# A change to a kernel

A Trainium2 kernel in raw Bass. Each change is traced through the code before it is run; then its result is given, and at the end why.

## The inputs

From the reference program:

~~~python
D_MODEL = 1024
BATCH = 1
SEQ = 1024
DEPTH = 2
DEC_BATCH = 8
DEC_SEQ = 4
PAST_LEN = 8192
PAGE_SIZE = 128
MIX_WIDTH = D_MODEL
MLA_DIM = MIX_WIDTH // 2
RWKV_DIM = MIX_WIDTH // 4
CONV_DIM = MIX_WIDTH - MLA_DIM - RWKV_DIM
MLA_HEADS = 8
MLA_V_DIM = MLA_DIM // MLA_HEADS
MLA_NOPE_DIM = 64
MLA_ROPE_DIM = 32
MLA_Q_RANK = 192
MLA_KV_RANK = 128
ROPE_THETA = 10000.0
ATTN_SCALE = (MLA_NOPE_DIM + MLA_ROPE_DIM) ** -0.5
Q_BLOCK = 128
RWKV_HEAD_DIM = 64
RWKV_HEADS = RWKV_DIM // RWKV_HEAD_DIM
DECAY_LORA = 64
ICLR_LORA = 64
GATE_LORA = 128
GN_EPS = 64e-5
CONV_WIDTH = 3
MLA_PROJ = MLA_Q_RANK + MLA_KV_RANK + MLA_ROPE_DIM
RWKV_PROJ = 3 * RWKV_DIM + DECAY_LORA + ICLR_LORA + GATE_LORA
CONV_PROJ = 3 * CONV_DIM
IN_COLS = MLA_PROJ + RWKV_PROJ + CONV_PROJ
N_GROUPS = 4
EXPERTS_PER_GROUP = 8
N_EXPERTS = N_GROUPS * EXPERTS_PER_GROUP
TOP_K = 2
EXPERT_FF = 256
MOE_BLOCK = 128
ALPHA = (2 * DEPTH) ** 0.25
BETA = (8 * DEPTH) ** -0.25
LN_EPS = 1e-5
RMS_EPS = 1e-6
~~~

The reference program's inputs, by name, type and shape:

~~~text
x_prompt: float32 [1, 1024, 1024]
x_sample: float32 [8, 4, 1024]
cache_ckv: float32 [2, 640, 128, 128]
cache_krope: float32 [2, 640, 128, 32]
state_wkv: float32 [2, 8, 4, 64, 64]
state_shift: float32 [2, 8, 1024]
state_conv: float32 [2, 8, 2, 256]
page_table: int32 [8, 64]
ln_in_g: float32 [1024]
ln_in_b: float32 [1024]
w_in: float32 [2, 1024, 2144]
g_qn: float32 [2, 192]
w_uq: float32 [2, 192, 8, 96]
g_kvn: float32 [2, 128]
w_uk: float32 [2, 128, 8, 64]
w_uv: float32 [2, 128, 8, 64]
mu_shift: float32 [2, 1024]
w0: float32 [2, 256]
w_decay: float32 [2, 64, 256]
a0: float32 [2, 256]
w_iclr: float32 [2, 64, 256]
w_gate_out: float32 [2, 128, 256]
k_k: float32 [2, 256]
k_a: float32 [2, 256]
r_k: float32 [2, 4, 64]
lnx_g: float32 [2, 256]
lnx_b: float32 [2, 256]
conv_w: float32 [2, 3, 256]
w_out: float32 [2, 1024, 1024]
ln1_g: float32 [2, 1024]
ln1_b: float32 [2, 1024]
w_group_router: float32 [2, 1024, 4]
b_group_router: float32 [2, 4]
w_expert_router: float32 [2, 1024, 32]
b_expert_router: float32 [2, 32]
w_exp_gate: float32 [2, 32, 1024, 256]
w_exp_up: float32 [2, 32, 1024, 256]
w_exp_down: float32 [2, 32, 256, 1024]
ln2_g: float32 [2, 1024]
ln2_b: float32 [2, 1024]
~~~

## The kernel

This version passes the check below. Parts that the changes do not touch are left out, as marked.

~~~python
from contextlib import ExitStack
import numpy as np
import concourse.bass as bass
from concourse import mybir
F32 = mybir.dt.float32
I32 = mybir.dt.int32
U32 = mybir.dt.uint32
ACT = mybir.ActivationFunctionType
ALU = mybir.AluOpType
AX = mybir.AxisListType
ds = bass.ds
L, D, P = 2, 1024, 128
SEQ, NB, NT = 1024, 8, 4
NPT = SEQ // P
TILES = NPT + 1
WS = NB * NT
TOK = SEQ + WS
PAGE, NPAGES, POOL = 128, 64, 640
QR, KR, RR = 192, 128, 32
# ... lines 20 to 23 left out
RH = 4
SCALE = (64 + 32) ** -0.5
ALPHA = (2 * L) ** 0.25
NE, FF, BLK = 32, 256, 128
NBLK = -(-TOK * 2 // BLK) - 1 + NE
# ... lines 29 to 33 left out
C_MP, C_MS = 384, 384 + 5 * 128
C_HEAD = C_MS + 5 * 32
C_HSEL = C_HEAD + 128
# ... lines 37 to 47 left out
C_END = C_MH + 1
# ... lines 49 to 51 left out
R_END = 868
# ... lines 53 to 96 left out
class Track:
    START = 256
    def __init__(self, before, stages):
        self.len, self.base, self.steps, at = {}, {}, {}, 0
# ... lines 101 to 107 left out
        self.before = [name for name, _, _ in before]
        self.next = 0
    def at(self, l, stage, i, step):
        k = self.base[stage] + self.steps[stage].index(step) + 1 + self.START
        if stage in self.before:
            return i * self.len[stage] + k if self.len[stage] else k
        return l * self.layer + i * self.len[stage] + (k + self.prologue)
    def begin(self, stage):
        self.stage, self.next = stage, 0
    def mark(self, step):
        assert self.steps[self.stage][self.next] == step, (self.stage, step, self.steps[self.stage][self.next])
        self.next += 1
# ... lines 120 to 130 stand in the diff
    pe_att = ["s0"] + sum([([f"s{h + 1}"] if h + 1 < NH else []) + [f"pt{h}"] + ([f"a{h - 1}"] if h else []) + [f"o{h}"]
                           for h in heads], []) + [f"a{NH - 1}"]
    act_att = sum([[f"p{h}", f"pt{h}", f"o{h}"] for h in heads], [])
    dve_att = ["s0"] + sum([([f"s{h + 1}"] if h + 1 < NH else []) + [f"pt{h}"] for h in heads], []) + ["a"]
    g4 = range(4)
    pe = Track([("init", 1, [])], [
        ("w", 1, ["wc"]), ("mix", NPT, PE_RW + PE_INV + ["u0", "st0", "u1", "st1"] + pe_att + ["mixT"]),
        ("smix", 1, PE_RW + PE_INV + ["u0", "st0"]),
# ... lines 139 to 159 stand in the diff
        def sb(name, shape, dt=F32):
            return ctx.enter_context(nc.sbuf_tensor(name, shape, dt))
        def sem(name):
            return ctx.enter_context(nc.semaphore(name))
        pe_t, act_t, dve_t, pool_t = tracks()
        pe_done, act_done, dve_done, pool_done = sem("pe_done"), sem("act_done"), sem("dve_done"), sem("pool_done")
        consts_in, x_in, ln_in, h_stored = sem("consts_in"), sem("x_in"), sem("ln_in"), sem("h_stored")
        w_in_s, w_out_s, h_in, rows_out, mix_out = sem("w_in_s"), sem("w_out_s"), sem("h_in"), sem("rows_out"), sem("mix_out")
        st_out, pages_in = sem("st_out"), sem("pages_in")
# ... lines 169 to 175 stand in the diff
        ckvs = big[:, 0:64 * KR].rearrange("p (v c) -> p v c", v=64)
        krs = big[:, 8192:8192 + 64 * RR]
        kT = [big[:, 10240 + 512 * b:10752 + 512 * b] for b in range(2)]
        krT4 = [big[:, 11264 + 128 * b:11392 + 128 * b] for b in range(2)]
        pS = big[:, 11520:13568]
        pST = [big[:, 13568 + 512 * b:14080 + 512 * b] for b in range(2)]
        w_out = big[:, 0:8192].rearrange("p (k n) -> p k n", k=8)
# ... lines 183 to 189 stand in the diff
        cst = sb("cst", [P, C_END])
        ident, ones = cst[:, C_ID:C_ID + P], cst[:, C_ONES:C_ONES + P]
        vec, vech = sb("vec", [P, V_END]), sb("vech", [P, 6])
        rows = sb("rows", [P, R_END])
# ... lines 194 to 203 left out
        h_t, hT = sb("h_t", [P, D]), sb("hT", [P, 8, P])
        rowt, ss, tmpr = sb("rowt", [P, MLA]), sb("ss", [P, 4]), sb("tmpr", [P, 256])
        cqT, qlT, qr, qrT = sb("cqT", [P, 2, P]), sb("qlT", [P, 8, P]), sb("qr", [P, 256]), sb("qrT", [RR, 8, P])
        prw = sb("prw", [P, 8 * (P + 1)])
        prv = prw[:, :].rearrange("p (f t) -> p f t", f=8)
        tokm = prw[:, 0:1024].rearrange("p (f t) -> p f t", f=8)
        carry = sb("carry", [P, 8, 1])
        shp = sb("shp", [P, 8, WS])
        xs = hT
        cvp, cvt, cvy = sb("cvp", [P, 2, P + 2]), sb("cvt", [P, 2, P]), sb("cvy", [P, 2, P])
        cvs = sb("cvs", [P, 2 * NB * 6])
        th, sg = sb("th", [64, P]), sb("sg", [P, P])
        tw, ta, lw, l0, l1, e_p, e_n, e_x, kk, kt, bt, at_, rt, t1, t2 = (
# ... lines 217 to 227 left out
        wT, mv, u2, u, yt, yt2 = (sb(n, [P, 256]) for n in "wT mv u2 u yt yt2".split())
        ST = sb("ST", [P, 2, 64])
        stS = sb("stS", [P, NB, 2, 64])
        gn = sb("gn", [P, 16])
# ... lines 232 to 240 left out
        dsel, nsel = sb("dsel", [P, 32]), sb("nsel", [32, 32])
        lg = sb("lg", [P, TILES, 36])
        gates = sb("gates", [P, 2, TILES])
# ... lines 244 to 250 stand in the diff
        pA, pB, pC, pD = (ps[:, 1024 * k:1024 * k + 1024] for k in range(4))
        def v3(t, n, w=P):
            return t[:, 0:n * w].rearrange("p (a b) -> p a b", a=n)
        def bc(t, shape):
            return t.unsqueeze(len(shape) - 1).to_broadcast(shape)
# ... lines 256 to 268 left out
        xd, mixd, ybd, idd = scratch["xd"], scratch["mixd"], scratch["ybd"], scratch["idd"]
        block = ctx.enter_context(nc.Block())
        @block.sync
        def _(sp):
            sp.dma_start(cst[:], a["cst"]).then_inc(consts_in, 16)
# ... lines 274 to 278 left out
            sp.sem_inc(h_stored, 16)
# ... lines 280 to 290 left out
            with sp.Fori(0, L) as l:
# ... lines 292 to 300 left out
                def tile_io(i, n, kind, W):
# ... lines 302 to 310 left out
                    sp.wait_ge(dve_done, dve_t.at(l, kind, i if kind == "mix" else 0, "rows"))
# ... lines 312 to 322 left out
                sp.wait_ge(dve_done, dve_t.at(l, "smix", 0, "idx"))
# ... lines 324 to 327 left out
                sp.dma_start(big[:, 0:8192], a["w_out"][ds(l, 1)].rearrange("l p n -> (l p) n")).then_inc(w_out_s, 16)
# ... lines 329 to 331 left out
                with sp.Fori(0, TILES) as i:
# ... lines 333 to 338 left out
                    sp.dma_start(xd[ds(i * P, P)], o_x).then_inc(x_out, 16)
                sp.dma_start(lnr[:], a["ln2"][ds(l, 1)].to_broadcast([P, 2 * D])).then_inc(w_out_s, 16)
                sp.dma_start(idd[0:CAP], a["zero_ids"]).then_inc(ids_init, 16)
# ... lines 342 to 358 stand in the diff
                    sp.dma_start(y_dram[ds(i * P, P)], c_h).then_inc(h_stored, 16)
            sp.wait_ge(h_stored, 16 * (TILES * (L + 1) + 1))
# ... lines 361 to 363 left out
        def _(pool):
            def rsqrt(x, shape):
                mh = cst[:shape[0], C_MH:C_MH + 1]
                return pool.tensor_tensor(x, x, (bc(mh, shape) if len(shape) == 3 else mh.to_broadcast(shape)), ALU.pow)
            def roots(l, i, kind, W):
                pool_t.begin(kind)
# ... lines 370 to 376 stand in the diff
                pool_t.begin(kind)
                pool.wait_ge(dve_done, dve_t.at(l, kind, i, "v"))
                rsqrt(lnt[:, 2:3], [P, 1]).then_inc(pool_done, pool_t.mark("rstd"))
            pool.sem_inc(pool_done, Track.START)
            with pool.Fori(0, TILES) as i:
                ln_root(0, i, "ln")
            with pool.Fori(0, L) as l:
# ... lines 384 to 386 left out
                with pool.Fori(0, NB) as b:
                    pool.wait_ge(pe_done, pe_t.at(l, "smix", 0, "cv"))
# ... lines 389 to 391 left out
                    pool.sem_inc(pool_holds, 1)
                    for g in range(4):
                        pool.indirect_dma_start(big[:, 2048 * g:2048 * g + 2048], None, a["cache_ckv"],
                                                bass.IndirectOffsetOnAxis(ap=pcur[:, g:g + 1], axis=0)).then_inc(pages_in, 16)
                        pool.indirect_dma_start(krs[:, 512 * g:512 * g + 512], None, a["cache_kr"],
                                                bass.IndirectOffsetOnAxis(ap=pcur[:, g:g + 1], axis=0)).then_inc(pages_in, 16)
                with pool.Fori(0, TILES) as i:
                    ln_root(l, i, "out")
                pool.wait_ge(dve_done, dve_t.at(l, "route", 0, "idx"))
                pool.wait_ge(ids_init, 16 * l + 16)
                pool.sem_inc(pool_holds, 1)
# ... lines 403 to 414 stand in the diff
                    pool.sem_inc(pool_holds, 1)
                    pool.indirect_dma_start(c_a, None, ybd[:], bass.IndirectOffsetOnAxis(ap=gcur[:, 0:1], axis=0)).then_inc(ya_in, 16)
                    pool.indirect_dma_start(c_b, None, ybd[:], bass.IndirectOffsetOnAxis(ap=gcur[:, 1:2], axis=0)).then_inc(ya_in, 16)
                    ln_root(l, i, "comb")
        @block.tensor
        def _(pe):
            def tr(out, in_, w=P):
                return pe.transpose(out, in_, ident[:w, :w])
            def mm(out, lhsT, rhs, start, stop, skip=True):
                return pe.matmul(out, lhsT, rhs, start=start, stop=stop, skip_group_check=skip)
            def hold(needed=True):
                if needed:
                    pe.sem_inc(pe_holds, 1)
            def rwkv_and_projections(l, i, kind, W):
                t = pe_t
                def A(step):
                    return act_t.at(l, kind, i, step)
                def V(step):
                    return dve_t.at(l, kind, i, step)
# ... lines 434 to 441 left out
                m.then_inc(pe_done, t.mark("hT"))
                pe.wait_ge(act_done, A("hT"))
# ... lines 444 to 447 left out
                m.then_inc(pe_done, t.mark("mla"))
# ... lines 449 to 453 left out
                pe.wait_ge(dve_done, V("rows"))
# ... lines 455 to 458 left out
                tr(pA[0:32, 3 * P:3 * P + W], rowt[:W, 320:352], W).then_inc(pe_done, t.mark("mlaT"))
                pe.wait_ge(act_done, A("mlaT"))
# ... lines 461 to 466 left out
                pe.wait_ge(dve_done, V("qr"))
# ... lines 468 to 470 left out
                m.then_inc(pe_done, t.mark("qrT"))
                pe.wait_ge(act_done, A("th"))
                pe.wait_ge(dve_done, V("sg"))
                hold(W < P)
                for f in range(2):
                    mm(pA[:, f * P:f * P + W], wlora[0:64, f * P:f * P + P], th[:, :W], True, True)
                    mm(pA[:, 512 + f * P:512 + f * P + W], wlora[64:128, f * P:f * P + P], xs[64:128, 6, :W], True, True)
                mm(pA[:W, 768:1024], sg[:, :W], wgate[:], True, True).then_inc(pe_done, t.mark("lora"))
                pe.wait_ge(dve_done, V("kk"))
# ... lines 480 to 487 stand in the diff
                for q, src in enumerate((xs[:, 4:6, :], bt, kt, at_)):
                    for f in range(2):
                        tr(pB[:W, (2 * q + f) * P:(2 * q + f + 1) * P], src[:, f, :W])
                for f in range(2):
                    m = mm(pA[:W, 1016 + 2 * f:1018 + 2 * f], t2[:, f, :W], cst[:, C_HSEL:C_HSEL + 2], True, True)
                m.then_inc(pe_done, t.mark("tokm"))
# ... lines 494 to 497 left out
                m.then_inc(pe_done, t.mark("gram"))
                pe.wait_ge(act_done, A("tokm"))
                pe.wait_ge(dve_done, V("gram"))
# ... lines 501 to 503 left out
                m.then_inc(pe_done, t.mark("mv"))
                x, xT = gD, gDT
                for r in range(ROUNDS):
                    if r:
                        pe.wait_ge(act_done, A(f"sq{r - 1}"))
                        pe.wait_ge(dve_done, V(f"sq{r - 1}"))
# ... lines 510 to 514 left out
                    x, xT = (gX, gXT) if r % 2 == 0 else (gD, gDT)
                    pe.wait_ge(act_done, A(f"sq{r}"))
                    pe.wait_ge(dve_done, V(f"sq{r}"))
                    if r:
                        pe.wait_ge(dve_done, V(f"rr{r - 1}"))
# ... lines 520 to 561 left out
            with pe.Fori(0, L) as l:
# ... lines 563 to 569 left out
                with pe.Fori(0, NPT) as i:
                    rwkv_and_projections(l, i, "mix", P)
                    def A(step):
                        return act_t.at(l, "mix", i, step)
                    def V(step):
                        return dve_t.at(l, "mix", i, step)
# ... lines 576 to 647 left out
                with pe.Fori(0, NB) as b:
                    pe_t.begin("satt")
                    n = l * NB + b
                    def A(step):
                        return act_t.at(l, "satt", b, step)
                    def V(step):
                        return dve_t.at(l, "satt", b, step)
# ... lines 655 to 717 left out
                with pe.Fori(0, TILES) as i:
# ... lines 719 to 731 left out
                    m.then_inc(pe_done, pe_t.mark("xT"))
                    pe.wait_ge(act_done, act_t.at(l, "out", i, "xT"))
                    pe.wait_ge(dve_done, dve_t.at(l, "out", i - 1, "lg"))
                    for k in range(8):
                        m = mm(pC[:, 0:36], o_xT[:, k * P:k * P + P], wr[:, k, :], k == 0, k == 7)
                    m.then_inc(pe_done, pe_t.mark("lg"))
                pe_t.begin("route")
# ... lines 739 to 771 stand in the diff
                return act.activation(out, in_, ACT.Copy)
            def rwkv_and_projections(l, i, kind, W):
                t = act_t
                t.begin(kind)
                def Pe(step):
                    return pe_t.at(l, kind, i, step)
                def V(step):
                    return dve_t.at(l, kind, i, step)
                tok = i if kind == "mix" else NPT
                act.wait_ge(pe_done, Pe("hT"))
                cp(hT[:, :, :W], v3(pA, 8)[:, :, :W]).then_inc(act_done, t.mark("hT"))
                act.wait_ge(pe_done, Pe("mla"))
                act.activation(tmpr[:W, 0:QR], pB[:W, 0:QR], ACT.Square, scale=QR ** -0.5, accum_out=ss[:W, 0:1])
                act.activation(sqj[:W, 0:KR], pB[:W, QR:QR + KR], ACT.Square, scale=KR ** -0.5, accum_out=ss[:W, 1:2]).then_inc(act_done, t.mark("ssq"))
                act.wait_ge(pe_done, Pe("rw"))
# ... lines 787 to 791 left out
                cp(prv[:, :, 1:W + 1], v3(pC, 8)[:, :, :W]).then_inc(act_done, t.mark("rwc"))
                act.wait_ge(pe_done, Pe("mlaT"))
# ... lines 794 to 797 left out
                cp(one(kvR[:W, ds(tok, 1), :]), rowt[:W, QR:QR + KR]).then_inc(act_done, t.mark("mlaT"))
                act.wait_ge(pe_done, Pe("q"))
                cp(qlT[:, :, :W], v3(pB, 8)[:, :, :W]).then_inc(act_done, t.mark("q"))
                act.wait_ge(pe_done, Pe("qrT"))
                cp(qrT[:, :, :W], v3(pA, 8)[0:RR, :, :W]).then_inc(act_done, t.mark("qrT"))
                act.wait_ge(dve_done, V("xs"))
# ... lines 804 to 829 left out
            with act.Fori(0, L) as l:
# ... lines 831 to 834 left out
                with act.Fori(0, NPT) as i:
                    rwkv_and_projections(l, i, "mix", P)
                    def Pe(step):
                        return pe_t.at(l, "mix", i, step)
                    def V(step):
                        return dve_t.at(l, "mix", i, step)
# ... lines 841 to 853 left out
                    cp(mixT[:, 0:6, :], v3(pA, 6)).then_inc(act_done, act_t.mark("mixT"))
                rwkv_and_projections(l, 0, "smix", WS)
                with act.Fori(0, NB) as b:
                    act_t.begin("satt")
                    def Pe(step):
                        return pe_t.at(l, "satt", b, step)
                    def V(step):
                        return dve_t.at(l, "satt", b, step)
                    act.wait_ge(pe_done, pe_t.at(l, "satt", b - 1, "pv"))
                    cp(qcur[:].rearrange("p (h t) -> p h t", h=NH), qlT[:, :, ds(NT * b, NT)]).then_inc(act_done, act_t.mark("cur"))
                    for g in range(16):
# ... lines 865 to 867 left out
                        cp(krT4[g % 2], pD[:, 896 * (g % 2):896 * (g % 2) + P]).then_inc(act_done, act_t.mark(name))
                    act.wait_ge(dve_done, V("neg"))
                    act.activation(pS, ps[:, 0:2048], ACT.Exp, bias=sm[:, 2:3], scale=SCALE, accum_out=sm[:, 3:4])
                    act.activation(pn[:], sn[:], ACT.Exp, bias=sm[0:32, 2:3], scale=SCALE, accum_out=sm[0:32, 4:5]).then_inc(act_done, act_t.mark("exp"))
                    act.wait_ge(pe_done, Pe("pnT"))
                    cp(pnT[:], pD[0:32, 736:768]).then_inc(act_done, act_t.mark("pnT"))
                    for g in range(4):
                        act.wait_ge(pe_done, Pe(f"pt{g}"))
                        cp(pST[g % 2], pC[:, 512 * (g % 2):512 * (g % 2) + 512]).then_inc(act_done, act_t.mark(f"pt{g}"))
                act_t.begin("sfin")
                act.wait_ge(pe_done, pe_t.at(l, "sfin", 0, "mixT"))
                cp(mixT[:, 0:6, :WS], v3(pA, 6)[:, :, :WS]).then_inc(act_done, act_t.mark("mixT"))
                with act.Fori(0, TILES) as i:
                    act_t.begin("out")
                    act.wait_ge(pe_done, pe_t.at(l, "out", i, "xT"))
                    cp(o_xT, pA).then_inc(act_done, act_t.mark("xT"))
                act_t.begin("route")
                act.wait_ge(dve_done, dve_t.at(l, "route", 0, "g"))
# ... lines 886 to 908 stand in the diff
                return dve.tensor_tensor(out, x, y, op)
            def layer_norm(l, i, kind, x, out):
# ... lines 911 to 916 left out
                dve.wait_ge(pool_done, pool_t.at(l, kind, i, "rstd"))
# ... lines 918 to 922 left out
            def rwkv_and_projections(l, i, kind, W):
# ... lines 924 to 928 left out
                def Pe(step):
                    return pe_t.at(l, kind, i, step)
                def A(step):
                    return act_t.at(l, kind, i, step)
# ... lines 933 to 939 left out
                dve.tensor_scalar(ss[:W, 2:4], ss[:W, 0:2], 1e-6, None, ALU.add).then_inc(dve_done, t.mark("ssx"))
# ... lines 941 to 990 left out
                tt(mixT[:, 6:8, :W], cvy[:, :, :W], c6[:, 0:2], ALU.mult).then_inc(dve_done, t.mark("conv"))
# ... lines 992 to 1003 left out
                tt(xs[:, :, :W], xs[:, :, :W], cur, ALU.add).then_inc(dve_done, t.mark("xs"))
                dve.wait_ge(act_done, A("th"))
                dve.tensor_scalar(sg[:, :W], sg[:, :W], 0.5, 0.5, ALU.mult, ALU.add).then_inc(dve_done, t.mark("sg"))
# ... lines 1007 to 1009 left out
                tt(t1[:, :, :W], kk[:, :, :W], kk[:, :, :W], ALU.mult).then_inc(dve_done, t.mark("kk"))
                dve.wait_ge(act_done, A("lora"))
# ... lines 1012 to 1020 left out
                    dve.drain()
                    src, k = dst, 2 * k
# ... lines 1023 to 1032 stand in the diff
                tt(bt[:, :, :W], kk[:, :, :W], ta[:, :, :W], ALU.mult)
                dve.drain()
                tt(t1[:, :, :W], t1[:, :, :W], bc(vech[:, 4:6], [P, 2, W]), ALU.add)
                tt(bt[:, :, :W], bt[:, :, :W], e_n[:, :, :W], ALU.mult)
                dve.drain()
                tt(kt[:, :, :W], xk, t1[:, :, :W], ALU.mult)
# ... lines 1039 to 1043 left out
                tt(kt[:, :, :W], kt[:, :, :W], e_n[:, :, :W], ALU.mult).then_inc(dve_done, t.mark("rkv"))
                dve.wait_ge(pe_done, Pe("gram"))
# ... lines 1046 to 1053 left out
                tt(gRT[:W, :, :W], gDT[:W, :, :W], eye, ALU.add).then_inc(dve_done, t.mark("gram"))
                for r in range(ROUNDS):
                    dve.wait_ge(pe_done, Pe(f"sq{r}"))
                    dve.tensor_copy((gXT if r % 2 == 0 else gDT)[:W, :, :W], v3(pC[:, 512:1024], 4)[:W, :, :W]).then_inc(dve_done, t.mark(f"sq{r}"))
                    dve.wait_ge(pe_done, Pe(f"rr{r}"))
                    tt(gR[:W, :, :W], gR[:W, :, :W], v3(pD, 4)[:W, :, :W], ALU.add)
                    tt(gRT[:W, :, :W], gRT[:W, :, :W], v3(pD[:, 512:1024], 4)[:W, :, :W], ALU.add).then_inc(dve_done, t.mark(f"rr{r}"))
                dve.wait_ge(pe_done, Pe("off1"))
                dve.tensor_copy(gDT[:W, :, :W], v3(pC[:, 512:1024], 4)[:W, :, :W]).then_inc(dve_done, t.mark("off1"))
# ... lines 1063 to 1107 left out
            def route(l):
# ... lines 1109 to 1114 left out
                def first(out, vals, best, rev, n):
# ... lines 1116 to 1216 left out
            with dve.Fori(0, L) as l:
# ... lines 1218 to 1227 left out
                    def Pe(step):
                        return pe_t.at(l, "mix", i, step)
                    def A(step):
                        return act_t.at(l, "mix", i, step)
# ... lines 1232 to 1273 left out
                for f in range(2):
                    last = e_p[:, f, :WS].rearrange("p (b t) -> p b t", b=NB)[:, :, NT - 1:NT]
# ... lines 1276 to 1279 left out
                dve.tensor_copy(sm[:, 5:6], ones[:, 0:1]).then_inc(dve_done, dve_t.mark("idx"))
                with dve.Fori(0, NB) as b:
                    dve_t.begin("satt")
                    def Pe(step):
                        return pe_t.at(l, "satt", b, step)
# ... lines 1285 to 1316 left out
                with dve.Fori(0, TILES) as i:
# ... lines 1318 to 1321 left out
                    dve.wait_ge(x_out, 16 * n + 16)
                    dve.wait_ge(w_out_s, 48 * l + 32)
                    dve.scalar_tensor_tensor(o_h, o_h, ALPHA, pB, ALU.mult, ALU.add)
                    dve.drain()
                    layer_norm(l, i, "out", o_h, o_x).then_inc(dve_done, dve_t.mark("x"))
# ... lines 1327 to 1351 stand in the diff
                    dve.wait_ge(xc_in, 16 * n + 16)
                    dve.wait_ge(w_out_s, 48 * l + 48)
# ... lines 1354 to 1360 left out
                    layer_norm(l, i, "comb", c_x, c_h).then_inc(dve_done, dve_t.mark("x"))
def feature_major(v, f):
    return np.moveaxis(v.reshape(v.shape[:-1] + (f, P)), -1, 0)
def layout(I):
    g = {k: np.asarray(v) for k, v in I.items()}
    A = {}
# ... lines 1367 to 1395 left out
    cv = np.zeros((L, P, 2, NB, 6), np.float32)
# ... lines 1397 to 1411 left out
def kernel(**inputs):
# ... lines 1413 to 1418 left out
    scratch = {n: nc.dram_tensor(n, s, t).ap() for n, s, t in
# ... lines 1420 to 1439 left out
~~~

## The check

Each version is built for the chip and then run in the instruction-level simulator with its race detector on. The run must end, and the outputs must be finite and agree with the reference within bounds. A version can fail by a data race, a semaphore race, a deadlock, NaN or inf, wrong values, a read of memory that it has not written, or a refusal by the build. The simulator fills memory that was never written with NaN and refuses most reads of bytes that still belong to an earlier tile.

## Change 1, to the kernel above

~~~diff
--- before.py
+++ after.py
@@ -120,11 +120,11 @@
         return 1
 ROUNDS = 3
 CH = P // 2
-PE_RW = ["hT", "mla", "rw", "cv", "mlaT", "q", "qrT", "lora", "kks", "tokm", "gram", "mv"]
+PE_RW = ["hT", "mla", "rw", "cv", "mlaT", "q", "qrT", "lora", "kks", "kkb", "tokm", "gram", "mv"]
 PE_INV = [x + str(r) for r in range(ROUNDS) for x in ("sq", "rr")] + ["off1", "off2", "off3", "wt"]
 ACT_RW = ["hT", "ssq", "rwc", "mlaT", "q", "qrT", "th", "lora", "exps", "tokm", "mv"]
 ACT_INV = ["sq" + str(r) for r in range(ROUNDS)] + ["off1", "off2", "wt"]
-DVE_RW = ["ssx", "rows", "qr", "conv", "xs", "sg", "kk", "logs", "kkx", "rkv", "gram"]
+DVE_RW = ["ssx", "rows", "qr", "conv", "xs", "sg", "kk", "logs", "kkx", "kkr", "rkv", "gram"]
 DVE_INV = [x + str(r) for r in range(ROUNDS) for x in ("sq", "rr")] + ["off1", "off2", "off3", "wt"]
 def tracks():
     heads = range(NH)
@@ -139,21 +139,22 @@
         ("satt", NB, ["new"] + sum([[f"k{g}a", f"k{g}b", f"k{g}c", f"k{g}d"] for g in g4], []) +
          ["scores", "mrow", "mbc", "pnT"] + [f"pt{g}" for g in g4] + ["pv"]),
         ("sfin", 1, ["a", "mixT"]), ("out", TILES, ["out", "xT", "lg"]), ("route", 1, ["rank"]),
-        ("moe", NBLK, ["xT", "gu", "hT", "dn"]), ("comb", TILES, [])])
+        ("moe0", 1, ["xT0", "-", "--", "gu0", "xT1"]), ("moe", NBLK, ["dn", "hT", "gu", "xT"]), ("moeN", 1, ["dn"]), ("comb", TILES, [])])
     act = Track([("init", 1, [])], [
         ("w", 1, ["wc"]), ("mix", NPT, ACT_RW + ACT_INV + act_att + ["mixT"]), ("smix", 1, ACT_RW + ACT_INV),
         ("satt", NB, ["cur"] + sum([[f"k{g}a", f"k{g}b", f"k{g}c", f"k{g}d"] for g in g4], []) +
          ["exp", "pnT"] + [f"pt{g}" for g in g4]),
         ("sfin", 1, ["mixT"]), ("out", TILES, ["xT"]), ("route", 1, ["e1", "e2"]),
-        ("moe", NBLK, ["xT", "gu", "hT", "dn"]), ("comb", TILES, [])])
+        ("moe0", 1, ["xT0", "gu0", "xT1"]), ("moe", NBLK, ["dn", "hT", "gu", "xT"]), ("moeN", 1, ["dn"]), ("comb", TILES, [])])
     dve = Track([("init", 1, ["zero"]), ("ln", TILES, ["v", "x"])], [
         ("w", 1, ["vec"]), ("mix", NPT, DVE_RW + DVE_INV + ["u0", "st0", "u1", "st1", "hnx", "yn"] + dve_att),
         ("smix", 1, DVE_RW + DVE_INV + ["u0", "st0", "hnx", "yn", "idx"]),
         ("satt", NB, ["cur"] + ["new", "max", "mrow", "neg", "den", "o"]),
         ("sfin", 1, ["a"]), ("out", TILES, ["v", "x", "lg"]), ("route", 1, ["g", "d", "E", "idx"]),
-        ("moe", NBLK, ["idx", "hid", "yb"]), ("comb", TILES, ["idx", "v", "x"])])
+        ("moe0", 1, ["hid0"]), ("moe", NBLK, ["yb", "hid"]), ("moeN", 1, ["yb"]), ("comb", TILES, ["idx", "v", "x"])])
     pool = Track([("ln", TILES, ["rstd"])], [("mix", NPT, ["rstd", "kkn", "hn"]), ("smix", 1, ["rstd", "kkn", "hn"]),
-                                             ("out", TILES, ["rstd"]), ("comb", TILES, ["rstd"])])
+                                             ("out", TILES, ["rstd"]),
+                                             ("moe", NBLK, ["idx"]), ("comb", TILES, ["rstd"])])
     return pe, act, dve, pool
 def build(nc, a, o, scratch):
     with ExitStack() as ctx:
@@ -169,7 +170,7 @@
         mixT_in, hx_in, x_out, ids_init, ids_out, ids_in = (sem("mixT_in"), sem("hx_in"), sem("x_out"), sem("ids_init"),
                                                            sem("ids_out"), sem("ids_in"))
         pe_holds, pool_holds = sem("pe_holds"), sem("pool_holds")
-        xb_in, wgu_in, wdn_in, yb_out = sem("xb_in"), [sem("wgu_in0"), sem("wgu_in1")], [sem("wdn_in0"), sem("wdn_in1")], sem("yb_out")
+        xb_in, wgu_in, wdn_in, yb_out = [sem("xb_in0"), sem("xb_in1")], [sem("wgu_in0"), sem("wgu_in1")], [sem("wdn_in0"), sem("wdn_in1")], sem("yb_out")
         ya_in, xc_in, mix_init, kv_free = sem("ya_in"), sem("xc_in"), sem("mix_init"), sem("kv_free")
         big = sb("big", [P, 8 * COLS])
         w_in = big[:, :].rearrange("p (k n) -> p k n", k=8)
@@ -183,7 +184,8 @@
         o_mixT, o_h, o_x, o_xT = (big[:, 8192 + 1024 * b:9216 + 1024 * b] for b in range(4))
         w_gu = [big[:, 4096 * b:4096 * b + 4096].rearrange("p (k n) -> p k n", k=8) for b in range(2)]
         w_dn = [big[:, 8192 + 2048 * b:10240 + 2048 * b].rearrange("p (k n) -> p k n", k=2) for b in range(2)]
-        xb, xbT, yb = (big[:, 12288 + 1024 * b:13312 + 1024 * b] for b in range(3))
+        xb = [big[:, 12288 + 3840 * b:13312 + 3840 * b] for b in range(2)]
+        xbT, yb = (big[:, 13312 + 1024 * b:14336 + 1024 * b] for b in range(2))
         gt, hid, hidT = (big[:, 15360 + 256 * b:15616 + 256 * b] for b in range(3))
         c_a, c_b, c_x, c_h = (big[:, 1024 * b:1024 + 1024 * b] for b in range(4))
         r_t = [big[:, 288 * b:288 * b + 288] for b in range(12)]
@@ -244,7 +246,7 @@
         pidx, pcur = sb("pidx", [P, 32], I32), sb("pcur", [P, 4], I32)
         tokid = sb("tokid", [P, TILES], I32)
         dsc, dga = sb("dsc", [P, 2 * TILES], I32), sb("dga", [P, 2 * TILES], I32)
-        idall, idcur, gcur = sb("idall", [P, NBLK], I32), sb("idcur", [P, 1], I32), sb("gcur", [P, 2], I32)
+        idall, idcur, gcur = sb("idall", [P, NBLK], I32), sb("idcur", [P, 2], I32), sb("gcur", [P, 2], I32)
         bexp = sb("bexp", [1, NBLK], I32)
         bns, lnt = sb("bns", [P, 2, 6]), sb("lnt", [P, 4])
         ps = ctx.enter_context(nc.psum_tensor("ps", [P, 4096], F32))
@@ -342,17 +344,17 @@
                 sp.wait_ge(ids_out, 16 * 2 * TILES * (l + 1))
                 sp.dma_start(idall[:], idd[0:CAP].rearrange("(b p) a -> p (b a)", p=P), allow_slow_non_contiguous=True).then_inc(ids_in, 16)
                 def weights(b, u):
-                    sp.wait_ge(pe_done, pe_t.at(l, "moe", b - 2, "gu"))
+                    sp.wait_ge(pe_done, pe_t.at(l, "moe", b - 3, "gu"))
                     e = sp.value_load(bexp[0:1, ds(b, 1)], min_val=0, max_val=NE - 1)
                     sp.dma_start(w_gu[u].rearrange("p k n -> p (k n)"), a["w_gu"][ds(l * NE + e, 1)].rearrange("e p n -> (e p) n")).then_inc(wgu_in[u], 16)
-                    sp.wait_ge(pe_done, pe_t.at(l, "moe", b - 2, "dn"))
+                    sp.wait_ge(pe_done, pe_t.at(l, "moe", b - 1, "dn"))
                     sp.dma_start(w_dn[u].rearrange("p k n -> p (k n)"), a["w_dn"][ds(l * NE + e, 1)].rearrange("e p n -> (e p) n")).then_inc(wdn_in[u], 16)
                 with sp.Fori(0, NBLK // 2) as j:
                     for u in range(2):
                         sp.wait_ge(dve_done, dve_t.at(l, "route", 0, "idx"))
                         weights(2 * j + u, u)
                 with sp.Fori(0, TILES) as i:
-                    sp.wait_ge(act_done, act_t.at(l, "moe", NBLK - 1, "dn"))
+                    sp.wait_ge(act_done, act_t.at(l, "moeN", 0, "dn"))
                     sp.wait_ge(dve_done, dve_t.at(l, "comb", i - 1, "x"))
                     sp.dma_start(c_x, xd[ds(i * P, P)]).then_inc(xc_in, 16)
                     sp.wait_ge(dve_done, dve_t.at(l, "comb", i, "x"))
@@ -370,7 +372,7 @@
                 pool.wait_ge(dve_done, dve_t.at(l, kind, i, "ssx"))
                 rsqrt(ss[:W, 2:4], [W, 2]).then_inc(pool_done, pool_t.mark("rstd"))
                 pool.wait_ge(dve_done, dve_t.at(l, kind, i, "kkx"))
-                rsqrt(t1[:, :, :W], [P, 2, W]).then_inc(pool_done, pool_t.mark("kkn"))
+                rsqrt(gn[:W, 0:4], [W, 4]).then_inc(pool_done, pool_t.mark("kkn"))
                 pool.wait_ge(dve_done, dve_t.at(l, kind, i, "hnx"))
                 rsqrt(gn[:W, 8:12], [W, 4]).then_inc(pool_done, pool_t.mark("hn"))
             def ln_root(l, i, kind):
@@ -403,12 +405,17 @@
                 for k in range(2 * TILES):
                     pool.indirect_dma_start(idd[:], bass.IndirectOffsetOnAxis(ap=dsc[:, k:k + 1], axis=0),
                                             tokid[:, k % TILES:k % TILES + 1], None).then_inc(ids_out, 16)
-                with pool.Fori(0, NBLK) as b:
-                    pool.wait_ge(x_out, 16 * TILES * (l + 1) + 16)
-                    pool.wait_ge(dve_done, dve_t.at(l, "moe", b, "idx"))
-                    pool.wait_ge(pe_done, pe_t.at(l, "moe", b - 1, "xT"))
-                    pool.sem_inc(pool_holds, 1)
-                    pool.indirect_dma_start(xb, None, xd[:], bass.IndirectOffsetOnAxis(ap=idcur[:, 0:1], axis=0)).then_inc(xb_in, 16)
+                with pool.Fori(0, NBLK // 2) as j:
+                    for u in range(2):
+                        b = 2 * j + u
+                        pool_t.begin("moe")
+                        pool.wait_ge(ids_in, 16 * l + 16)
+                        pool.wait_ge(x_out, 16 * TILES * (l + 1) + 16)
+                        pool.wait_ge(pe_done, pe_t.at(l, "moe", b - 4, "xT"))
+                        pool.tensor_copy(idcur[:, u:u + 1], idall[:, ds(b, 1)]).then_inc(pool_done, pool_t.mark("idx"))
+                        pool.wait_ge(pool_done, pool_t.at(l, "moe", b, "idx"))
+                        pool.sem_inc(pool_holds, 1)
+                        pool.indirect_dma_start(xb[u], None, xd[:], bass.IndirectOffsetOnAxis(ap=idcur[:, u:u + 1], axis=0)).then_inc(xb_in[u], 16)
                 with pool.Fori(0, TILES) as i:
                     pool.wait_ge(yb_out, 16 * NBLK * (l + 1) + 16)
                     pool.wait_ge(dve_done, dve_t.at(l, "comb", i, "idx"))
@@ -480,8 +487,13 @@
                 pe.wait_ge(act_done, A("lora"))
                 hold(W < P)
                 for f in range(2):
-                    m = mm(pA[:, 256 + f * P:256 + f * P + W], cst[:, C_HEAD:C_HEAD + P], t1[:, f, :W], True, True)
+                    m = mm(pA[:W, 256 + 2 * f:258 + 2 * f], t1[:, f, :W], cst[:, C_HSEL:C_HSEL + 2], True, True)
                 m.then_inc(pe_done, t.mark("kks"))
+                pe.wait_ge(dve_done, V("kkr"))
+                hold(W < P)
+                for f in range(2):
+                    m = tr(pA[:, 256 + f * P:256 + f * P + W], yt[:W, f * P:f * P + P], W)
+                m.then_inc(pe_done, t.mark("kkb"))
                 pe.wait_ge(dve_done, V("rkv"))
                 pe.wait_ge(act_done, A("q"))
                 hold(W < P)
@@ -739,33 +751,65 @@
                 pe.wait_ge(dve_done, dve_t.at(l, "route", 0, "E"))
                 mm(pA[:, 0:288], cst[:, C_LT:C_LT + P], r_t[4], True, True)
                 mm(pA[:, 512:800], ones, r_t[4], True, True).then_inc(pe_done, pe_t.mark("rank"))
-                with pe.Fori(0, NBLK // 2) as j:
-                    for b2 in range(2):
-                        b = 2 * j + b2
-                        pe_t.begin("moe")
-                        n = l * NBLK + b
-                        def A(step, back=0):
-                            return act_t.at(l, "moe", b - back, step)
-                        pe.wait_ge(dve_done, dve_t.at(l, "moe", b, "idx"))
-                        pe.wait_ge(xb_in, 16 * n + 16)
-                        for k in range(8):
-                            m = tr(pA[:, k * P:k * P + P], xb[:, k * P:k * P + P])
-                        m.then_inc(pe_done, pe_t.mark("xT"))
-                        pe.wait_ge(act_done, A("xT"))
-                        pe.wait_ge(wgu_in[b2], (l * (NBLK // 2) + j) * 16 + 16)
-                        for k in range(8):
-                            m = mm(pB[:, 0:512], xbT[:, k * P:k * P + P], w_gu[b2][:, k, :], k == 0, k == 7)
-                        m.then_inc(pe_done, pe_t.mark("gu"))
-                        pe.wait_ge(dve_done, dve_t.at(l, "moe", b, "hid"))
+                def nth(j):
+                    return (l * (NBLK // 2) + j) * 16 + 16
+                def xT(u, j):
+                    pe.wait_ge(xb_in[u], nth(j))
+                    for k in range(8):
+                        m = tr(pA[:, k * P:k * P + P], xb[u][:, k * P:k * P + P])
+                    return m
+                def gu(u, j):
+                    pe.wait_ge(wgu_in[u], nth(j))
+                    for k in range(8):
+                        m = mm(pB[:, 0:512], xbT[:, k * P:k * P + P], w_gu[u][:, k, :], k == 0, k == 7)
+                    return m
+                def dn(u, j, before):
+                    pe.wait_ge(act_done, act_t.at(l, "moe", before, "hT"))
+                    pe.wait_ge(act_done, act_t.at(l, "moe", before, "dn"))
+                    pe.wait_ge(dve_done, dve_t.at(l, "moe", before, "yb"))
+                    pe.wait_ge(wdn_in[u], nth(j))
+                    for q in range(2):
                         for k in range(2):
-                            m = tr(pC[:, k * P:k * P + P], hid[:, k * P:k * P + P])
-                        m.then_inc(pe_done, pe_t.mark("hT"))
-                        pe.wait_ge(act_done, A("hT"))
-                        pe.wait_ge(wdn_in[b2], (l * (NBLK // 2) + j) * 16 + 16)
-                        for q in range(2):
-                            for k in range(2):
-                                m = mm(pD[:, 512 * q:512 * q + 512], hidT[:, k * P:k * P + P], w_dn[b2][:, k, 512 * q:512 * q + 512], k == 0, k == 1)
-                        m.then_inc(pe_done, pe_t.mark("dn"))
+                            m = mm(pD[:, 512 * q:512 * q + 512], hidT[:, k * P:k * P + P], w_dn[u][:, k, 512 * q:512 * q + 512], k == 0, k == 1)
+                    return m
+                pe_t.begin("moe0")
+                xT(0, 0).then_inc(pe_done, pe_t.mark("xT0"))
+                pe.wait_ge(act_done, act_t.at(l, "moe0", 0, "xT0"))
+                pe.sem_inc(pe_done, pe_t.mark("-") + pe_t.mark("--"))
+                gu(0, 0).then_inc(pe_done, pe_t.mark("gu0"))
+                xT(1, 0).then_inc(pe_done, pe_t.mark("xT1"))
+                def cycle(j, u, first=False, last=False):
+                    b, t = 2 * j + u, pe_t
+                    t.begin("moe")
+                    if first and u == 0:
+                        pe.wait_ge(pe_done, pe_t.at(l, "moe", -1, "xT"))
+                        pe.sem_inc(pe_done, t.mark("dn"))
+                    else:
+                        dn(1 - u, j + u - 1, b - 1).then_inc(pe_done, t.mark("dn"))
+                    pe.wait_ge(dve_done, dve_t.at(l, "moe", b - 1, "hid"))
+                    for k in range(2):
+                        m = tr(pC[:, k * P:k * P + P], hid[:, k * P:k * P + P])
+                    m.then_inc(pe_done, t.mark("hT"))
+                    if last and u == 1:
+                        pe.wait_ge(pe_done, pe_t.at(l, "moe", b, "hT"))
+                        pe.sem_inc(pe_done, t.mark("gu"))
+                    else:
+                        pe.wait_ge(act_done, act_t.at(l, "moe", b - 1, "xT"))
+                        gu(1 - u, j + u).then_inc(pe_done, t.mark("gu"))
+                    if last:
+                        pe.wait_ge(pe_done, pe_t.at(l, "moe", b, "gu"))
+                        pe.sem_inc(pe_done, t.mark("xT"))
+                    else:
+                        xT(u, j + 1).then_inc(pe_done, t.mark("xT"))
+                for odd in range(2):
+                    cycle(0, odd, first=True)
+                with pe.Fori(1, NBLK // 2 - 1) as j:
+                    for odd in range(2):
+                        cycle(j, odd)
+                for odd in range(2):
+                    cycle(NBLK // 2 - 1, odd, last=True)
+                pe_t.begin("moeN")
+                dn(1, NBLK // 2 - 1, NBLK - 1).then_inc(pe_done, pe_t.mark("dn"))
         @block.scalar
         def _(act):
             def cp(out, in_):
@@ -886,23 +930,58 @@
                 act.activation(r_t[0][:, 0:36], r_t[0][:, 0:36], ACT.Exp).then_inc(act_done, act_t.mark("e1"))
                 act.wait_ge(dve_done, dve_t.at(l, "route", 0, "d"))
                 act.activation(r_t[1][:, 36:45], r_t[1][:, 36:45], ACT.Exp).then_inc(act_done, act_t.mark("e2"))
-                with act.Fori(0, NBLK) as b:
-                    act_t.begin("moe")
-                    n = l * NBLK + b
-                    def Pe(step):
-                        return pe_t.at(l, "moe", b, step)
-                    act.wait_ge(pe_done, Pe("xT"))
-                    cp(xbT, pA).then_inc(act_done, act_t.mark("xT"))
-                    act.wait_ge(pe_done, Pe("gu"))
-                    act.activation(gt, pB[:, 0:256], ACT.Tanh, scale=0.5).then_inc(act_done, act_t.mark("gu"))
-                    act.wait_ge(pe_done, Pe("hT"))
-                    cp(hidT, pC[:, 0:256]).then_inc(act_done, act_t.mark("hT"))
-                    act.wait_ge(pe_done, Pe("dn"))
+                def x_T(stage, b, pe_step, step):
+                    act.wait_ge(pe_done, pe_t.at(l, stage, b, pe_step))
+                    cp(xbT, pA).then_inc(act_done, act_t.mark(step))
+                def tanh_gate(stage, b, pe_step, step):
+                    act.wait_ge(pe_done, pe_t.at(l, stage, b, pe_step))
+                    act.activation(gt, pB[:, 0:256], ACT.Tanh, scale=0.5).then_inc(act_done, act_t.mark(step))
+                def rows_of(stage, b):
+                    n = l * NBLK + b - 1
+                    act.wait_ge(pe_done, pe_t.at(l, stage, b if stage == "moe" else 0, "dn"))
                     act.wait_ge(yb_out, 16 * n + 16)
                     cp(yb[:, 512:1024], pD[:, 512:1024]).then_inc(act_done, act_t.mark("dn"))
-                    act.wait_ge(dve_done, dve_t.at(l, "moe", b, "yb"))
-                    act.wait_ge(act_done, act_t.at(l, "moe", b, "dn"))
-                    act.dma_start(ybd[ds(b * P, P)], yb).then_inc(yb_out, 16)
+                def store(stage, b):
+                    at = b if stage == "moe" else 0
+                    act.wait_ge(dve_done, dve_t.at(l, stage, at, "yb"))
+                    act.wait_ge(act_done, act_t.at(l, stage, at, "dn"))
+                    act.dma_start(ybd[ds((b - 1) * P, P)], yb).then_inc(yb_out, 16)
+                act_t.begin("moe0")
+                x_T("moe0", 0, "xT0", "xT0")
+                tanh_gate("moe0", 0, "gu0", "gu0")
+                x_T("moe0", 0, "xT1", "xT1")
+                def cycle(j, u, first=False, last=False):
+                    b = 2 * j + u
+                    act_t.begin("moe")
+                    if first and u == 0:
+                        act.wait_ge(act_done, act_t.at(l, "moe", -1, "xT"))
+                        act.sem_inc(act_done, act_t.mark("dn"))
+                    else:
+                        rows_of("moe", b)
+                    act.wait_ge(pe_done, pe_t.at(l, "moe", b, "hT"))
+                    cp(hidT, pC[:, 0:256]).then_inc(act_done, act_t.mark("hT"))
+                    if not (first and u == 0):
+                        store("moe", b)
+                    if last and u == 1:
+                        act.wait_ge(act_done, act_t.at(l, "moe", b, "hT"))
+                        act.sem_inc(act_done, act_t.mark("gu"))
+                    else:
+                        tanh_gate("moe", b, "gu", "gu")
+                    if last:
+                        act.wait_ge(act_done, act_t.at(l, "moe", b, "gu"))
+                        act.sem_inc(act_done, act_t.mark("xT"))
+                    else:
+                        x_T("moe", b, "xT", "xT")
+                for odd in range(2):
+                    cycle(0, odd, first=True)
+                with act.Fori(1, NBLK // 2 - 1) as j:
+                    for odd in range(2):
+                        cycle(j, odd)
+                for odd in range(2):
+                    cycle(NBLK // 2 - 1, odd, last=True)
+                act_t.begin("moeN")
+                rows_of("moeN", NBLK)
+                store("moeN", NBLK)
         @block.vector
         def _(dve):
             def tt(out, x, y, op):
@@ -1023,10 +1102,12 @@
                 assert src is l1
                 tt(l0[:, :, :W], l1[:, :, :W], lw[:, :, :W], ALU.subtract).then_inc(dve_done, t.mark("logs"))
                 dve.wait_ge(pe_done, Pe("kks"))
+                dve.tensor_scalar(gn[:W, 0:4], pA[:W, 256:260], 1e-24, None, ALU.max).then_inc(dve_done, t.mark("kkx"))
+                dve.wait_ge(pool_done, pool_t.at(l, kind, i, "kkn"))
+                dve.tensor_copy(yt[:W].rearrange("p (h v) -> p h v", h=RH), bc(gn[:W, 0:4], [W, RH, 64])).then_inc(dve_done, t.mark("kkr"))
                 dve.wait_ge(act_done, A("exps"))
-                dve.tensor_scalar(t1[:, :, :W], v3(pA[:, 256:512], 2)[:, :, :W], 1e-24, None, ALU.max).then_inc(dve_done, t.mark("kkx"))
-                dve.wait_ge(pool_done, pool_t.at(l, kind, i, "kkn"))
-                tt(kk[:, :, :W], kk[:, :, :W], t1[:, :, :W], ALU.mult)
+                dve.wait_ge(pe_done, Pe("kkb"))
+                tt(kk[:, :, :W], kk[:, :, :W], v3(pA[:, 256:512], 2)[:, :, :W], ALU.mult)
                 dve.drain()
                 tt(t1[:, :, :W], ta[:, :, :W], pf(V_KA, 2), ALU.mult)
                 dve.scalar_tensor_tensor(at_[:, :, :W], kk[:, :, :W], -1.0, e_x[:, :, :W], ALU.mult, ALU.mult)
@@ -1327,25 +1408,43 @@
                     dve.wait_ge(pe_done, pe_t.at(l, "out", i, "lg"))
                     tt(one(lg[:, ds(i, 1), :]), pC[:, 0:36], rows[:, R_BR:R_BR + 36], ALU.add).then_inc(dve_done, dve_t.mark("lg"))
                 route(l)
-                with dve.Fori(0, NBLK) as b:
+                def hidden(gu_done, step):
+                    dve.wait_ge(act_done, gu_done)
+                    dve.scalar_tensor_tensor(gt, gt, 1.0, pB[:, 0:256], ALU.add, ALU.mult)
+                    dve.drain()
+                    dve.scalar_tensor_tensor(hid, gt, 0.5, pB[:, 256:512], ALU.mult, ALU.mult).then_inc(dve_done, dve_t.mark(step))
+                def rows_of(stage, b):
+                    dve.wait_ge(pe_done, pe_t.at(l, stage, b if stage == "moe" else 0, "dn"))
+                    dve.wait_ge(yb_out, 16 * (l * NBLK + b - 1) + 16)
+                    dve.tensor_copy(yb[:, 0:512], pD[:, 0:512]).then_inc(dve_done, dve_t.mark("yb"))
+                dve_t.begin("moe0")
+                hidden(act_t.at(l, "moe0", 0, "gu0"), "hid0")
+                def cycle(j, u, first=False, last=False):
+                    b = 2 * j + u
                     dve_t.begin("moe")
-                    n = l * NBLK + b
-                    def Pe(step):
-                        return pe_t.at(l, "moe", b, step)
-                    dve.wait_ge(ids_in, 16 * l + 16)
-                    dve.wait_ge(pe_done, pe_t.at(l, "moe", b - 1, "xT"))
-                    dve.tensor_copy(idcur[:], idall[:, ds(b, 1)]).then_inc(dve_done, dve_t.mark("idx"))
-                    dve.wait_ge(act_done, act_t.at(l, "moe", b, "gu"))
-                    dve.scalar_tensor_tensor(gt, gt, 1.0, pB[:, 0:256], ALU.add, ALU.mult)
-                    dve.drain()
-                    dve.scalar_tensor_tensor(hid, gt, 0.5, pB[:, 256:512], ALU.mult, ALU.mult).then_inc(dve_done, dve_t.mark("hid"))
-                    dve.wait_ge(pe_done, Pe("dn"))
-                    dve.wait_ge(yb_out, 16 * n + 16)
-                    dve.tensor_copy(yb[:, 0:512], pD[:, 0:512]).then_inc(dve_done, dve_t.mark("yb"))
+                    if first and u == 0:
+                        dve.wait_ge(dve_done, dve_t.at(l, "moe", -1, "hid"))
+                        dve.sem_inc(dve_done, dve_t.mark("yb"))
+                    else:
+                        rows_of("moe", b)
+                    if last and u == 1:
+                        dve.wait_ge(dve_done, dve_t.at(l, "moe", b, "yb"))
+                        dve.sem_inc(dve_done, dve_t.mark("hid"))
+                    else:
+                        hidden(act_t.at(l, "moe", b, "gu"), "hid")
+                for odd in range(2):
+                    cycle(0, odd, first=True)
+                with dve.Fori(1, NBLK // 2 - 1) as j:
+                    for odd in range(2):
+                        cycle(j, odd)
+                for odd in range(2):
+                    cycle(NBLK // 2 - 1, odd, last=True)
+                dve_t.begin("moeN")
+                rows_of("moeN", NBLK)
                 with dve.Fori(0, TILES) as i:
                     dve_t.begin("comb")
                     n = l * TILES + i
-                    dve.wait_ge(dve_done, dve_t.at(l, "moe", NBLK - 1, "yb"))
+                    dve.wait_ge(dve_done, dve_t.at(l, "moeN", 0, "yb"))
                     dve.tensor_copy(gcur[:, 0:1], dga[:, ds(i, 1)])
                     dve.tensor_copy(gcur[:, 1:2], dga[:, ds(TILES + i, 1)]).then_inc(dve_done, dve_t.mark("idx"))
                     dve.wait_ge(ya_in, 32 * n + 32)
~~~

### Trace

1. The hunks in order.
 - Tracks: PE gains `kkb`, DVE gains `kkr`. Stage `moe` becomes `moe0`, `moe`, `moeN` on PE, ACT and DVE. Pool gains `moe` with `idx`.
 - Semaphores: `xb_in` becomes a pair.
 - Buffers: `xb` becomes two slices of `big`; `xbT` and `yb` are respelled; `idcur` is [P,2].
 - SP: the waits of `weights` and the `c_x` wait change.
 - Pool: `kkn` works on `gn[:W, 0:4]`; the gather loop copies its own indices.
 - PE: `kks` is token-major in `pA[:W, 256:260]`, `kkb` transposes `yt`, and the MoE is a skewed pipeline.
 - ACT and DVE: matching cycles; the DVE key norm goes through `gn` and `yt`.

2. Buffers. COLS is 352+1024+768 = 2144, so `big` has 17152 columns. `xb[0]` is 12288:13312, `xbT` 13312:14336, `yb` 14336:15360, `gt`/`hid`/`hidT` 15360:16128, and `xb[1]` 16128:17152. It ends exactly at the tensor's end with no overlap. `w_dn` ends at 12288. Total SBUF grows by 4 bytes a partition.

3. Track arithmetic. NBLK = 17-1+32 = 48, which is even. Let B be the end of `moe0` on each engine.
 - PE: `xT0`=B-4, `-`=B-3, `--`=B-2, `gu0`=B-1, `xT1`=B. So `at("moe",-1,"xT")`=B, `(-1,"gu")`=B-1 and `(-2,"xT")`=B-4 name the prologue steps.
 - ACT: `xT0`=B-2, `gu0`=B-1, `xT1`=B, matching (-1,gu) and (-1,xT).
 - DVE: `hid0`=B, equal to (-1,hid).

4. Can a bare `sem_inc` overtake an engine increment? PE's increment by 2 follows the wait for ACT `xT0`, itself after PE `xT0`. The cycle 0 `dn` increment waits for B first. Cycle 46 waits for its `gu` before the `xT` increment. Cycle 47 waits for `hT`, then for its `gu`. ACT and DVE do likewise: (-1,xT) before `dn`, `hT` before `gu`, `gu` before `xT`, (-1,hid) before `yb`, `yb` before `hid`. Each increment has its predecessor landed.

5. Which block does each cycle serve? Cycle c does `dn` of c-1, `hT` of c, `gu` of c+1, `xT` of c+2.
 - c=0: `gu(1, 0)` and `xT(0, 1)`, blocks 1 and 2.
 - c=1: `dn(0, 0, 0)`, `gu(0, 1)` and `xT(1, 1)`, blocks 0, 2, 3.
 - c=20 (j=10): `dn(1, 9, 19)`, `gu(1, 10)` and `xT(0, 11)`, blocks 19, 21, 22.
 - c=45: `xT(1, 23)`, block 47. c=46: `gu(1, 23)`, block 47. `moeN`: `dn(1, 23, 47)`.
 Slots and `nth` counts agree with 24 uses a layer.

6. PSUM reuse.
 - pA: `xT` of c follows the wait for ACT (c-1,xT), the last reader. At `moe0`, DVE's reads of the ranks precede route `idx`, which precedes scatter, `ids_out`, `ids_in`, the gather and `xb_in[0]`.
 - pB: `gu` of c follows `wait_ge(dve_done, ... b - 1, "hid")`.
 - pC: the transpose follows `dn`, which waited for ACT `hT` of c-1.
 - pD: `dn` waits for ACT `dn` and DVE `yb` of c-1. Their copies read separate banks.

7. SBUF reuse. ACT writes `xbT` after PE `xT` of c, which is after `gu` of c; the Trainium skill's TensorE page states that matmuls complete in program order. `hidT` is written after PE `hT` of c, past `dn` of c. `hid` is rewritten after ACT `gu` of c, past PE's transpose. `gt` is rewritten after PE `gu`, which waited for DVE's `hid`.

8. `yb` and its store. Cycle 1 waits `yb_out` for 768l+16, the count before any store of the layer. Cycle 47 expects 46 stores more, `moeN` 47 more. The store waits for both halves and goes to row (b-1)*128. Comb's 768(l+1)+16 is met by 48 stores.

9. SP weights. Block b's `w_gu` waits for `gu` in cycle b-3, which is block b-2. `w_dn` waits for `dn` in cycle b-1, also block b-2. For b=0 the latter is B-3, released by the bare increment after `xT0`. Does this deadlock? `xT0` needs only the gather, and `w_gu[0]` is already issued, so it moves. For b=1, `w_gu[1]` goes out before the wait for B+1, and `gu0`/`xT1` do not need `w_dn`. For b=2, `w_gu[0]` waits for B-1 and is issued before waiting for `dn` of cycle 1. No cycle forms.

10. Pool gather. b=0 and b=1 wait on counts B-12 and B-8, already passed. b=2 waits for `xT0`, b=3 for `xT1`, b=47 for cycle 43, block 45. Thus both `xb[u]` and `idcur[:, u]` are free, with one DMA in flight per semaphore. `idall` arrives through `ids_in`. The copy is SBUF to SBUF of small int32 ids, and Pool waits for its `idx` before the DMA reads it. Could `xb[1]` hit live `w_in` data? The `x_out` wait places it after all projections.

11. Exit. `c_x` waits for ACT `moeN` `dn`, after the last `gu` and `dn` on PE. DVE comb waits for `moeN` `yb`. The next `w_in` load's wait is left out; its region also holds comb's buffers.

12. Key norm values. `t1[:, f, :W]` as lhsT with the two-column selector gives [W,2] head sums, columns 2f and 2f+1. Clamp, power and broadcast to 64 columns a head give `yt[t, 64h+v]`. The transpose puts feature 128f+p in `pA[:, 256+128f:...]`, the layout of `kk`. The same factor as with the block-of-heads matrix results. For W=32 only written rows are read and `ident[:32,:32]` fits.

13. Key norm ordering. DVE now reads pA bank 0 before `exps`. Does ACT still read it? PE `kks` waited for ACT `lora`; the ACT `exps` lines are left out, but the old `kks` write to this bank was equally unordered with them. `t1` is read by PE `kks` and rewritten after `kkb`. PE overwrites columns 256:260 only after `kkr`, past DVE's read. The next PE writes wait for `rkv`. DVE waits `kkn` before reading `gn`.

14. Does `yt` hold anything live? The previous tile's PE readers finished, because `kks` is later in PE order. Whether another value sits in `yt` or `gn[:, 0:4]` within this tile is in lines left out; the names place both in the later output normalisation.

15. Weighing. No printed line yields a fault. The riskiest new access is the gather into `xb[u]`, closed by `pe_t.at(l, "moe", b - 4, "xT")`; next is `yt` borrowed for the broadcast, closed for older readers by the `kks` wait. The forecast is that the version finishes with right values.

Verdict before the run: it passes the check (chance of passing: 87 in 100).

### Result

The version passed the check.

## Why change 1 passed

A near version failed with a semaphore race:

~~~text
SemaphoreRace: Activation (I-3416) waits for semaphore $100 pe_done >= 1001, which can be met by PE (I-2608) (incremented it to 1000), PE (I-2623) (incremented it to 1001) and also by PE (I-2608) (incremented it to 1000), PE (I-2624) (incremented it to 1003): on hardware the wait may pass after either.
~~~

From that version to this one:

~~~diff
--- before.py
+++ after.py
@@ -775,6 +775,6 @@
                 pe_t.begin("moe0")
                 xT(0, 0).then_inc(pe_done, pe_t.mark("xT0"))
+                pe.wait_ge(act_done, act_t.at(l, "moe0", 0, "xT0"))
                 pe.sem_inc(pe_done, pe_t.mark("-") + pe_t.mark("--"))
-                pe.wait_ge(act_done, act_t.at(l, "moe0", 0, "xT0"))
                 gu(0, 0).then_inc(pe_done, pe_t.mark("gu0"))
                 xT(1, 0).then_inc(pe_done, pe_t.mark("xT1"))
@@ -783,4 +783,5 @@
                     t.begin("moe")
                     if first and u == 0:
+                        pe.wait_ge(pe_done, pe_t.at(l, "moe", -1, "xT"))
                         pe.sem_inc(pe_done, t.mark("dn"))
                     else:
@@ -791,4 +792,5 @@
                     m.then_inc(pe_done, t.mark("hT"))
                     if last and u == 1:
+                        pe.wait_ge(pe_done, pe_t.at(l, "moe", b, "hT"))
                         pe.sem_inc(pe_done, t.mark("gu"))
                     else:
@@ -796,4 +798,5 @@
                         gu(1 - u, j + u).then_inc(pe_done, t.mark("gu"))
                     if last:
+                        pe.wait_ge(pe_done, pe_t.at(l, "moe", b, "gu"))
                         pe.sem_inc(pe_done, t.mark("xT"))
                     else:
@@ -952,4 +955,5 @@
                     act_t.begin("moe")
                     if first and u == 0:
+                        act.wait_ge(act_done, act_t.at(l, "moe", -1, "xT"))
                         act.sem_inc(act_done, act_t.mark("dn"))
                     else:
@@ -960,8 +964,10 @@
                         store("moe", b)
                     if last and u == 1:
+                        act.wait_ge(act_done, act_t.at(l, "moe", b, "hT"))
                         act.sem_inc(act_done, act_t.mark("gu"))
                     else:
                         tanh_gate("moe", b, "gu", "gu")
                     if last:
+                        act.wait_ge(act_done, act_t.at(l, "moe", b, "gu"))
                         act.sem_inc(act_done, act_t.mark("xT"))
                     else:
@@ -1418,8 +1424,10 @@
                     dve_t.begin("moe")
                     if first and u == 0:
+                        dve.wait_ge(dve_done, dve_t.at(l, "moe", -1, "hid"))
                         dve.sem_inc(dve_done, dve_t.mark("yb"))
                     else:
                         rows_of("moe", b)
                     if last and u == 1:
+                        dve.wait_ge(dve_done, dve_t.at(l, "moe", b, "yb"))
                         dve.sem_inc(dve_done, dve_t.mark("hid"))
                     else:
~~~

The change pads its shared step counts with bare increments. The easiest break is `pe.sem_inc(pe_done, pe_t.mark("-") + pe_t.mark("--"))` after `xT(0, 0)`. The rule comes from the Trainium skill's PSUM page: the sequencer waits only for earlier instructions to be dispatched, so a sequencer increment can fire while TensorE work is still in flight.

In the near version this increment came before `pe.wait_ge(act_done, act_t.at(l, "moe0", 0, "xT0"))`. The message has a wait for `pe_done >= 1001` that can be met from 1000 either by I-2623 (to 1001) or by I-2624 (to 1003). The printed tracks give PE 744 steps up to `rank` in layer 0, which with START of 256 is 1000. So I-2623 is the last transpose of `xT0`, and I-2624 is the +2. ACT could then copy `pA` into `xbT` before the transposes land (not run).

With the wait first, the +2 is issued only after ACT has copied, hence after `xT0` has landed. Every other bare step increment of the MoE follows a wait for the step before it. Examples are `pe.wait_ge(pe_done, pe_t.at(l, "moe", -1, "xT"))` before `dn`, and the waits for `hT` and `gu` before the padded `gu` and `xT`. ACT and DVE do the same. The run names only the first pair, so that the others would race is likely, not run.

On a chip. No chip run of this version is shown, and a pass in the simulator leaves that open.

The trace in hindsight. Step 4 decided it: it asked whether a bare `sem_inc` could overtake an engine increment, and found the predecessor awaited at each place. It cited no rule for the danger; the PSUM page supplies it. Steps 3 and 9 support it: with `xT0` at B-4 the +2 reaches B-2, which releases SP's wait for B-3. Steps 13 and 14 rested partly on left-out lines: what ACT's `exps` reads in `pA`, and whether `yt` or `gn[:, 0:4]` is live within the tile. The pass settles both for the simulator only, as it does the possible deadlock over `w_dn` in step 9.

To carry over. When a pipeline is skewed and its unused steps are padded with bare `sem_inc` on a semaphore that engine instructions also increment, check that each padding increment follows a wait or an explicit drain showing that the preceding engine step completed, or is ordered after every wait that it could meet too early.
